# A change to a kernel

A Trainium2 kernel in Tile for eight cores. Each change is traced through the code before it is run; then its result is given, and at the end why.

## The inputs

From the reference program:

~~~python
D_MODEL = 1024
BATCH = 1
SEQ = 128
DEPTH = 1
DEC_BATCH = 1
DEC_SEQ = 1024
PAST_LEN = 128
GRID_W = 64
N_HEADS = 4
QK_DIM = 64
V_DIM = 2 * QK_DIM
ATTN_W = N_HEADS * V_DIM
CONV_CH = D_MODEL // 2
DW_WIDTH = 31
D_FF = 2816
FFN_DW_WIDTH = 3
ROPE_THETA = 10000.0
EPS = 1e-6
Q_BLOCK = 128
N_MOD = 6
IN_COLS = 3 * ATTN_W + 2 * CONV_CH + 2 * D_MODEL
kernel_name = 'hybrid_diffattn_conformer_diffusion_step'
_first_inputs = setup_float32
_narrow_inputs = setup_float32
~~~

The reference program's inputs, by name, type and shape, before any split over the cores:

~~~text
x_prompt: bfloat16 [1, 128, 1024]
x_sample: bfloat16 [1, 1024, 1024]
cache_k: bfloat16 [1, 1, 128, 4, 128]
cache_v: bfloat16 [1, 1, 128, 4, 128]
c: bfloat16 [1, 1024]
c_ctx: bfloat16 [1024]
w_ada: bfloat16 [1, 1024, 6144]
b_ada: bfloat16 [1, 6144]
w_norm1: bfloat16 [1, 1024]
w_in: bfloat16 [1, 1024, 4608]
lambda_q1: bfloat16 [1, 64]
lambda_k1: bfloat16 [1, 64]
lambda_q2: bfloat16 [1, 64]
lambda_k2: bfloat16 [1, 64]
w_head_norm: bfloat16 [1, 128]
w_attn_proj: bfloat16 [1, 512, 1024]
w_conv_dw: bfloat16 [1, 31, 512]
conv_ln_g: bfloat16 [1, 512]
conv_ln_b: bfloat16 [1, 512]
w_conv_proj: bfloat16 [1, 512, 1024]
w_out: bfloat16 [1, 1024, 1024]
w_norm2: bfloat16 [1, 1024]
w_up: bfloat16 [1, 1024, 5632]
w_ffn_dw: bfloat16 [1, 3, 5632]
w_down: bfloat16 [1, 2816, 1024]
w_final_norm: bfloat16 [1024]
~~~

## The kernel

This version passes the check below. Parts that the changes do not touch are left out, as marked.

~~~python
import numpy as np
import concourse.bass as bass
import concourse.tile as tile
from concourse import mybir
from concourse.libnrt import PhysicalAddress, logical_to_physical_core_id
from concourse.kernels.custom_comms.operand import get_peer_info
F32 = mybir.dt.float32
F16 = mybir.dt.float16
BF16 = mybir.dt.bfloat16
I32 = mybir.dt.int32
ACT = mybir.ActivationFunctionType
ALU = mybir.AluOpType
AX = mybir.AxisListType
EN = mybir.EngineType
NCORE = 8
P = 128
D = 1024
KD = 8
H = 4
FF = 2816
NFB = 22
INC = 4608
EPS = 1e-6
RG = [list(range(NCORE))]
def input_shard_spec():
    return {}
def _rope_tables():
    T = 1024
    rows = T // 64
    row = np.repeat(np.arange(rows, dtype=np.float32), 64)
    col = np.tile(np.arange(64, dtype=np.float32), rows)
# ... lines 32 to 40 left out
def _consts():
    m = np.zeros((P, P), np.float32)
    for p in range(P):
        m[p ^ 16, p] = 1.0
    return m
def _core_consts():
    m = np.zeros((8, P, 8), np.float32)
    for r in range(8):
        m[r, :, 4] = float(r > 0)
        m[r, :, 5] = float(r < 7)
    return m.reshape(8 * P, 8)
def _to_rank(arm, r):
    log = arm.logical - arm.logical % 8 + r
    dst = PhysicalAddress.from_phys(logical_to_physical_core_id(log, arm.node_id_4), node_id=arm.pa.node_id)
    return dst, get_peer_info(arm.pa, dst)
def _from_ranks(arm):
    n = 0
    for r in range(8):
        src, _ = _to_rank(arm, r)
        n += bin(get_peer_info(src, arm.pa).peer_dma_mask).count("1")
    return n
def kernel(tc, ins, outs):
# ... lines 63 to 66 left out
    y_p, y_s, new_k, new_v = outs
# ... lines 68 to 72 left out
    with contextlib.ExitStack() as es:
# ... lines 74 to 85 left out
        def bank(dt=F32, n=None, name="pb"):
            return ps.tile([P, n or (512 if dt == F32 else 1024)], dt, tag="pb", name=name)
        def bank2(dt=F32, name="S"):
            return psA.tile([P, 1024 if dt == F32 else 2048], dt, tag="S", name=name)
        M = tc.manual_schedule(engines={EN.PE, EN.Activation, EN.DVE, EN.Pool, EN.SP})
        M.__enter__()
        vec1 = sE.tile([49, P], BF16, name="vec1")
        vec2 = sE.tile([P, P], BF16, name="vec2")
        vec3 = sE.tile([P, P], BF16, name="vec3")
# ... lines 95 to 100 left out
        wz = sE.tile([P, 512], BF16, name="wz")
        nc.vector.memset(wz[:], 0.0)
        epst = sb.tile([P, 1], F32, name="epst")
        nc.vector.memset(epst[:], EPS)
        dum = sb.tile([P, 4], F32, name="dum")
# ... lines 106 to 108 left out
        pid = nc.partition_id()
# ... lines 110 to 113 left out
        def wdma(out, in_):
            d = nc.sync.dma_start(out=out, in_=in_)
            if len(wq) >= 3:
                tc.add_manual_dep(d.ins, wq[-3].ins.name, mybir.DependencyInfo(mybir.DependencyClass.Sync, mybir.DependencyReason.DATA), reason="short DMA queue")
            wq.append(d)
            return d
        wa1_t = wp.tile([P, 4096], BF16, tag="w", name="wa1")
        wa1 = wa1_t[:, 0:2048].rearrange("p (k c) -> p k c", k=KD)
        wdma(wa1, w_ada.rearrange("(k p) c -> p k c", p=P)[:, :, bass.ds(pid * 256, 256)])
        xt = sE.tile([P, D], BF16, name="xt")
        nc.sync.dma_start(out=xt[:], in_=xs[bass.ds(pid * 128, 128), :])
        ba = sb.tile([1, 768], BF16, name="ba")
        nc.scalar.dma_start(out=ba[:, 0:256], in_=b_ada[:, bass.ds(pid * 256, 256)])
        xp = sE.tile([16, D], BF16, name="xp")
        nc.scalar.dma_start(out=xp[:], in_=xpr[bass.ds(pid * 16, 16), :])
        def wload(src):
            k = src.shape[0] // P
            t = wp.tile([P, 4096], BF16, tag="w", name="wt")
            v = t[:, 0:k * src.shape[1]].rearrange("p (k c) -> p k c", k=k)
            s = src.rearrange("(k p) c -> p k c", p=P)
            for i in range(2):
                wdma(v[:, i * k // 2:(i + 1) * k // 2, :], s[:, i * k // 2:(i + 1) * k // 2, :])
            return v
        W = {}
        def wmain(nm):
            c0 = {"q": 0, "k": 512, "v": 1024, "u0": 1536, "u1": 2048, "g0": 2560, "g1": 3072, "g2": 3584, "g3": 4096}[nm]
            W[nm] = wload(w_in[:, c0:c0 + 512])
        nc.sync.dma_start(out=vec2[0:124, :], in_=cdw)
        rotf = sE.tile([P, P], F32, name="rotf")
        nc.sync.dma_start(out=rotf[:], in_=const_d[:, :])
        rope = sE.tile([P, 2, P], F32, name="rope")
        nc.sync.dma_start(out=rope[:].rearrange("p a b -> p (a b)"), in_=rope_d[bass.ds(pid * 128, 128), :])
        xh = sE.tile([60, D], BF16, name="xh")
# ... lines 147 to 154 left out
        corec = sb.tile([P, 8], F32, name="corec")
        nc.sync.dma_start(out=corec[:], in_=core_d[bass.ds(pid * 128, 128), :])
        ck = sE.tile([P, 512], BF16, name="ck")
        nc.sync.dma_start(out=ck[:], in_=ins["cache_k"][0, 0].rearrange("t h d -> t (h d)"))
        cvv = sA.tile([P, 512], BF16, name="cvv")
        nc.sync.dma_start(out=cvv[:], in_=ins["cache_v"][0, 0].rearrange("t h d -> t (h d)"))
        lamt = sE.tile([P, 4, 64], BF16, name="lamt")
# ... lines 162 to 165 left out
        idb = sb.tile([P, P], BF16, name="idb")
        onesb = sb.tile([P, P], BF16, name="onesb")
        nc.gpsimd.memset(onesb[:], 1.0)
        nc.gpsimd.affine_select(out=idb[:], in_=onesb[:], pattern=[[-1, P]], compare_op=ALU.is_equal, fill=0.0, base=0, channel_multiplier=1)
        one2 = sb.tile([1, 2], BF16, name="one2")
        nc.vector.memset(one2[:], 1.0)
        ssx = sb.tile([P, 3], F32, name="ssx")
        nc.vector.memset(ssx[:], 1.0)
        onesk = sb.tile([P, P], BF16, name="onesk")
        nc.vector.memset(onesk[:], 1.0 / 1024)
        ones5 = sb.tile([P, P], F16, name="ones5")
        nc.vector.memset(ones5[:], 1.0 / 512)
        ones5b = sb.tile([P, P], BF16, name="ones5b")
        nc.vector.memset(ones5b[:], 1.0 / 512)
        id16 = sb.tile([P, P], F16, name="id16")
        nc.vector.tensor_copy(out=id16[:], in_=idb[:])
        eye16 = sb.tile([16, 16], F32, name="eye16")
        nc.vector.tensor_copy(out=eye16[:], in_=idb[0:16, 0:16])
        mhalf = sb.tile([P, 1], F32, name="mhalf")
        nc.vector.memset(mhalf[:], -0.5)
        def newton(x, shape, pool, nm):
            y = pool.tile(shape, F32, name=nm + "y")
            t = pool.tile(shape, F32, name=nm + "t")
            xm = pool.tile(shape, F32, name=nm + "m")
            nc.vector.tensor_scalar(out=y[:].bitcast(I32), in0=x.bitcast(I32), scalar1=-0.5, scalar2=1597463007.0, op0=ALU.mult, op1=ALU.add)
            nc.vector.tensor_scalar(out=xm[:], in0=x, scalar1=-0.5, scalar2=None, op0=ALU.mult)
            for _ in range(2):
                nc.vector.tensor_tensor(t[:], y[:], xm[:], op=ALU.mult)
                nc.vector.tensor_tensor(t[:], t[:], y[:], op=ALU.mult)
                nc.vector.scalar_tensor_tensor(y[:], t[:], 1.5, y[:], op0=ALU.add, op1=ALU.mult)
            return y
        def rsq(out, x, eps):
            if eps:
                nc.vector.tensor_scalar(out=out, in0=x, scalar1=eps, scalar2=None, op0=ALU.add)
                x = out
            nc.gpsimd.tensor_tensor(out, x, mhalf[0:out.shape[0], :].to_broadcast([out.shape[0], out.shape[-1]]), op=ALU.pow)
        def ada(wa, bslice, n):
            mp = bank()
            for k in range(KD):
                nc.tensor.matmul(mp[0:2, 0:n], lhsT=sc[:, k, :], rhs=wa[:, k, :], start=(k == 0), stop=False)
            nc.tensor.matmul(mp[0:2, 0:n], lhsT=one2[:], rhs=bslice, start=False, stop=True)
            return mp
        def warm(n):
            wb = bank()
            for i in range(n):
                nc.tensor.matmul(wb[:], lhsT=wz[:, 0:P], rhs=wz[:], start=True, stop=True)
        def modT(src, nch):
            mps = bank()
            for c in range(nch):
                nc.tensor.matmul(mps[:, c * 16:c * 16 + 16], lhsT=src[:, c * P:(c + 1) * P], rhs=eye16[:], start=True, stop=True)
            return mps
        all2 = sA.tile([16, 512], F32, name="all2")
        mine2 = sA.tile([2, 512], F32, name="mine2")
        vT = sb.tile([P, 49], F32, name="vT")
        cT = vT[:, 0:16]
        wn1, wn2, wfn = vT[:, 16:24], vT[:, 24:32], vT[:, 32:40]
        hn = vT[:, 48:49]
        junk_t = sE.tile([P, 4, P], F32, tag="t1", name="junk")
        junk = junk_t[:].rearrange("p a b -> p (a b)").bitcast(BF16)
        junk2_t = sE.tile([P, 4, P], F32, tag="t2", name="junk2")
        junk2 = junk2_t[:].rearrange("p a b -> p (a b)").bitcast(BF16)
        xn = sE.tile([P, D], F16, tag="xn", name="xn")
        xpn = sE.tile([16, D], F16, name="xpn")
        qz = sA.tile([P, 2, H, 144], F16, name="qz")
        with tc.collective(replica_groups=RG, shared_outs=[all2[:]], sems=1) as cc:
            warm(6)
            tp = bank(BF16)
            nc.tensor.transpose(tp[:, 0:24], vec1[0:24, :], idb[0:24, 0:24])
            nc.vector.tensor_copy(out=vT[:, 0:24], in_=tp[:, 0:24])
            tcn = sb.tile([P, 16], F32, name="tcn")
            nc.scalar.activation(tcn[:], cT, ACT.Tanh, scale=0.5)
            sc2 = sb.tile([P, 16], F32, name="sc2")
            nc.vector.scalar_tensor_tensor(sc2[:], tcn[:], 1.0, cT, op0=ALU.add, op1=ALU.mult)
            sc = sb.tile([P, KD, 2], F16, name="sc")
            nc.vector.tensor_scalar(out=sc[:].rearrange("p k j -> p j k"), in0=sc2[:].rearrange("p (j k) -> p j k", j=2),
                                    scalar1=0.5, scalar2=None, op0=ALU.mult)
            warm(4)
            mp1 = ada(wa1, ba[:, 0:256], 256)
            sent = nc.vector.tensor_copy(out=mine2[:, 0:256], in_=mp1[0:2, 0:256])
            tc.add_manual_dep(hold1.ins, sent.ins.name, mybir.DependencyInfo(mybir.DependencyClass.Sync, mybir.DependencyReason.DATA), reason="exchange first")
            inc = cc.remote_dma_broadcast_einops(all2[:, 0:256], mine2[:, 0:256], remote_sem=cc.sems[0], repeat="R p f -> S (R p) f")
            cc.wait_inc(cc.sems[0], inc, acquire=[all2[:, 0:256]])
        nc.scalar.activation(junk, xt[:], ACT.Square, accum_out=ssx[:, 0:1])
        nc.scalar.activation(junk2[0:16, :], xp[:], ACT.Square, accum_out=ssx[0:16, 1:2])
# ... lines 250 to 253 left out
        nc.scalar.dma_start(out=vec3[:], in_=fdw[0:128, :])
        nc.scalar.dma_start(out=ba[:, 256:768], in_=b_ada[:, bass.ds(pid * 512 + 2048, 512)])
        rx = sb.tile([P, 3], F32, name="rx")
        for j in range(2):
            rsq(rx[:, j:j + 1], ssx[:, j:j + 1], D * EPS)
            src, dst, n = ((xt, xn, P), (xp, xpn, 16))[j]
            for hf in range(2):
                fs = slice(hf * 512, hf * 512 + 512)
                nc.vector.tensor_scalar(out=dst[:, fs], in0=src[:, fs], scalar1=rx[0:n, j:j + 1], scalar2=32.0, op0=ALU.mult, op1=ALU.mult)
        nc.gpsimd.memset(qz[64:128, 0, :, :], 0.0)
        nc.gpsimd.memset(qz[0:64, 1, :, :], 0.0)
        warm(5)
        xnT = sE.tile([P, KD, 144], F16, name="xnT")
        xnTp = [bank(F16) for _ in range(2)]
        for kk in range(KD):
            nc.tensor.transpose(xnTp[kk // 4][:, kk % 4 * 144:kk % 4 * 144 + 128], xn[:, kk * P:(kk + 1) * P], id16[:])
        warm(2)
        for kk in range(KD):
            nc.tensor.transpose(xnTp[kk // 4][:, kk % 4 * 144 + 128:kk % 4 * 144 + 144], xpn[:, kk * P:(kk + 1) * P], id16[0:16, 0:16])
        nc.vector.tensor_copy(out=xnT[:, 0:4, :], in_=xnTp[0][:, 0:576].rearrange("p (k t) -> p k t", k=4))
        nc.scalar.copy(xnT[:, 4:8, :], xnTp[1][:, 0:576].rearrange("p (k t) -> p k t", k=4))
        diags = {}
        def mkdiag(blk):
            diag = wk.tile([P, 31, P], BF16, tag="diag", bufs=3, name="diag")
            for a, b in ((0, 11), (11, 21), (21, 31)):
                nc.gpsimd.affine_select(out=diag[:, a:b, :], in_=cvwv[:, blk, a:b].unsqueeze(2).to_broadcast([P, b - a, P]),
                                        pattern=[[0, b - a], [-1, P]], compare_op=ALU.is_equal, fill=0.0, base=0, channel_multiplier=1)
            diags[blk] = diag
        warm(2)
        rotm = sA.tile([P, P], F16, name="rotm")
        nc.vector.tensor_copy(out=rotm[:], in_=rotf[:])
        m1p = modT(all2, 2)
        mod1 = sb.tile([P, 2, 8, 2], F32, name="mod1")
        nc.vector.tensor_copy(out=mod1[:].rearrange("p a (r c) j -> p c (a r) j", c=2), in_=m1p[:, 0:32].rearrange("p (c r j) -> p c r j", c=2, r=8))
        A1 = sb.tile([P, 8, 2], F32, name="A1")
        nc.vector.scalar_tensor_tensor(A1[:], mod1[:, 1, :, :], 1.0, wn1.unsqueeze(2).to_broadcast([P, 8, 2]), op0=ALU.add, op1=ALU.mult)
        warm(3)
        h1T = sA.tile([P, KD, 144], F16, name="h1T")
        h1U = sA.tile([P, KD, 204], F16, name="h1U")
        hp_ = sE.tile([P, KD, 16], F32, name="hp_")
        nc.gpsimd.tensor_tensor(hp_[:], xnT[:, :, 128:144], A1[:, :, 1].unsqueeze(2).to_broadcast([P, KD, 16]), op=ALU.mult)
        nc.gpsimd.tensor_tensor(h1T[:, :, 128:144], hp_[:], mod1[:, 0, :, 1].unsqueeze(2).to_broadcast([P, KD, 16]), op=ALU.add)
        for kk in range(KD):
            if kk in (2, 5, 7):
                nc.scalar.activation(h1T[:, kk, 0:128], xnT[:, kk, 0:128], ACT.Identity, scale=A1[:, kk, 0:1], bias=mod1[:, 0, kk, 0:1])
            else:
                nc.vector.tensor_scalar(out=h1T[:, kk, 0:128], in0=xnT[:, kk, 0:128], scalar1=A1[:, kk, 0:1], scalar2=mod1[:, 0, kk, 0:1],
# ... lines 301 to 303 left out
        tpc = bank(BF16)
        nc.tensor.transpose(tpc[:, 0:124], vec2[0:124, :], idb[0:124, 0:124])
        cvwb = sA.tile([P, 124], BF16, name="cvwb")
        cvwv = cvwb[:].rearrange("p (j b) -> p b j", b=4)
        def proj(w, c, h, dst):
            for kk in range(KD):
                nc.tensor.matmul(dst, lhsT=w[:, kk, c * P:(c + 1) * P], rhs=h[:, kk, :], start=(kk == 0), stop=(kk == KD - 1))
        kmsg = sA.tile([P, 576], F16, name="kmsg")
        vmsg = sA.tile([P, 512], F16, name="vmsg")
        vpm = sA.tile([16, 512], F16, name="vpm")
        cosb = rope[:, 0, :].unsqueeze(1).to_broadcast([P, 4, P])
        sinb = rope[:, 1, :].unsqueeze(1).to_broadcast([P, 4, P])
        def qk(nm, filler=None):
            scl = 0.125 if nm == "q" else 1.0
            pre = sE.tile([P, 4, P], F16, tag="pre", name="pre")
            t1 = sE.tile([P, 4, P], F32, tag="t1", name="t1")
            t2 = sE.tile([P, 4, P], F32, tag="t2", name="t2")
            o2 = kmsg[:, 512:576].rearrange("p (h t) -> p h t", h=H)
            for hp in range(2):
# ... lines 323 to 326 left out
                pv = pt[:, 0:288].rearrange("p (b t) -> p b t", b=2)
                nc.scalar.activation(pre[:, hs, :], pv[:, :, 0:128], ACT.Copy, scale=scl)
                if nm == "k":
                    nc.scalar.activation(o2[:, hs, :], pv[:, :, 128:144], ACT.Copy, scale=scl)
                else:
                    for br in range(2):
                        rr = slice(br * 64, br * 64 + 64)
                        nc.scalar.activation(qz[rr, br, hs, 128:144], pv[rr, :, 128:144], ACT.Copy, scale=scl)
                nc.vector.scalar_tensor_tensor(t1[:, hs, :], pv[:, :, 0:128], scl, cosb[:, 0:2, :], op0=ALU.mult, op1=ALU.mult)
            for hp in range(2):
# ... lines 337 to 349 left out
        kva = sA.tile([P, NCORE, 576], F16, name="kva")
        vva = sA.tile([P, NCORE, 512], F16, name="vva")
        vpa = sA.tile([P, 512], F16, name="vpa")
        with tc.collective(replica_groups=RG, shared_outs=[kva[:], vva[:], vpa[:]], sems=3) as cc:
            vt = bank()
            def vpart(a, b):
                for kk in range(a, b):
                    nc.tensor.matmul(vt[:], lhsT=h1T[:, kk, 0:128], rhs=W["v"][:, kk, :], start=(kk == 0), stop=(kk == KD - 1))
            ksent = qk("k", lambda hp: vpart(0, 1) if hp == 0 else vpart(1, 3))
            tc.add_manual_dep(wq[hold3].ins, ksent.ins.name, mybir.DependencyInfo(mybir.DependencyClass.Sync, mybir.DependencyReason.DATA), reason="exchange first")
            i1 = cc.remote_dma_broadcast_einops(kva[:], kmsg[:], remote_sem=cc.sems[0], repeat="R p f -> S p R f")
            vpart(3, 8)
            kready = nc.scalar.copy(vmsg[:], vt[:])
            i3 = cc.remote_dma_broadcast_einops(vva[:], vmsg[:], remote_sem=cc.sems[2], repeat="R p f -> S p R f")
            nc.vector.tensor_scalar(out=cvwb[:], in0=tpc[:, 0:124], scalar1=0.5, scalar2=None, op0=ALU.mult)
            nc.vector.tensor_copy(out=h1U[:, :, 15:143], in_=h1T[:, :, 0:128])
            nc.vector.tensor_copy(out=h1U[:, :, 173:189], in_=h1T[:, :, 128:144])
            xhn = sE.tile([60, D], F16, name="xhn")
            nc.vector.tensor_scalar(out=xhn[:], in0=xh[:], scalar1=rx[0:60, 2:3], scalar2=32.0, op0=ALU.mult, op1=ALU.mult)
            vt2 = bank()
            for kk in range(KD):
                nc.tensor.matmul(vt2[0:16, :], lhsT=h1T[:, kk, 128:144], rhs=W["v"][:, kk, :], start=(kk == 0), stop=(kk == KD - 1))
            nc.scalar.copy(vpm[:], vt2[0:16, :])
            i2 = cc.remote_dma_broadcast_einops(vpa[:], vpm[:], remote_sem=cc.sems[1], repeat="R p f -> S (R p) f")
            cc.wait_inc(cc.sems[0], i1, acquire=[kva[:]])
            cc.wait_inc(cc.sems[2], i3, acquire=[vva[:]])
            cc.wait_inc(cc.sems[1], i2, acquire=[vpa[:]])
        mkdiag(0)
        mkdiag(1)
        xhT = sE.tile([P, 480], F16, name="xhT")
        xhTp = bank(F16)
        for kk in range(KD):
            nc.tensor.transpose(xhTp[:, kk * 60:kk * 60 + 60], xhn[:, kk * P:(kk + 1) * P], id16[0:60, 0:60])
        nc.scalar.copy(xhT[:], xhTp[:, 0:480])
        hm_t = sE.tile([P, 4, P], F32, name="hm")
        hm = hm_t[:].rearrange("p a b -> p (a b)")[:, 0:480].rearrange("p (k j t) -> p k j t", k=KD, j=2)
# ... lines 386 to 391 left out
        lp = sE.tile([P, 2, 64], F32, name="lp")
        nc.vector.tensor_tensor(lp[:], lamt[:].rearrange("p (a b) c -> p a b c", b=2)[:, :, 0, :],
                                lamt[:].rearrange("p (a b) c -> p a b c", b=2)[:, :, 1, :], op=ALU.mult)
        ls = sb.tile([P, 2], F32, name="ls")
        nc.vector.tensor_reduce(ls[:], lp[:], axis=AX.X, op=ALU.add)
        le = sb.tile([P, 2], F32, name="le")
        nc.scalar.activation(le[:], ls[:], ACT.Exp)
        nlam = sb.tile([P, 1], F32, name="nlam")
        nc.vector.scalar_tensor_tensor(nlam[:], le[:, 1:2], -0.2, le[:, 0:1], op0=ALU.add, op1=ALU.subtract)
        ckT = sA.tile([P, 512], BF16, name="ckT")
        tpk = bank(BF16)
        for h in range(H):
            nc.tensor.transpose(tpk[:, h * P:(h + 1) * P], ck[:, h * P:(h + 1) * P], idb[:])
        nc.scalar.copy(ckT[:], tpk[:, 0:512])
        xT = sb.tile([P, KD, 144], BF16, name="xT")
        def xT_tr(g):
            t = bank(BF16)
            for k in range(4):
                kk = g * 4 + k
                nc.tensor.transpose(t[:, k * 144:k * 144 + 128], xt[:, kk * P:(kk + 1) * P], idb[:])
                nc.tensor.transpose(t[:, k * 144 + 128:k * 144 + 144], xp[:, kk * P:(kk + 1) * P], idb[0:16, 0:16])
            nc.scalar.copy(xT[:, g * 4:(g + 1) * 4, :], t[:, 0:576].rearrange("p (k t) -> p k t", k=4))
        hold2 = len(wq)
        wmain("u0")
        tc.add_manual_dep(wq[hold2].ins, kready.ins.name, mybir.DependencyInfo(mybir.DependencyClass.Sync, mybir.DependencyReason.DATA), reason="exchange first")
        wmain("g0")
        wa2 = wload(w_ada[:, bass.ds(pid * 512 + 2048, 512)])
        wmain("g1")
        wmain("g2")
        wmain("g3")
        qk("q", xT_tr)
        tp2 = bank(BF16)
        nc.tensor.transpose(tp2[:, 0:128], vec2[:], idb[:])
        nc.tensor.transpose(tp2[:, 128:256], vec3[:], idb[:])
        nc.tensor.transpose(tp2[:, 256:305], vec1[0:49, :], idb[0:49, 0:49])
        nc.vector.tensor_copy(out=vT[:, 24:49], in_=tp2[:, 280:305])
        fwv = sb.tile([P, 132], F32, name="fwv")
        nc.vector.tensor_copy(out=fwv[:, 0:128], in_=tp2[:, 128:256])
        nc.vector.tensor_copy(out=fwv[:, 128:132], in_=tp2[:, 124:128])
        hn8 = sb.tile([P, 1], F32, name="hn8")
        nc.vector.tensor_scalar(out=hn8[:], in0=hn, scalar1=0.8, scalar2=None, op0=ALU.mult)
        lnh = sb.tile([P, 8], F32, name="lnh")
        nc.vector.tensor_scalar(out=lnh[:], in0=vT[:, 40:48], scalar1=0.5, scalar2=None, op0=ALU.mult)
        sC = sA.tile([P, 8, P], F32, name="sC")
        mxC = sb.tile([P, 8], F32, name="mxC")
        for g in range(2):
            scp = bank()
            for i in range(4):
                h, br = (g * 4 + i) // 2, i % 2
                nc.tensor.matmul(scp[:, i * P:(i + 1) * P], lhsT=qz[:, br, h, 0:128], rhs=ckT[:, h * P:(h + 1) * P], start=True, stop=True)
            nc.scalar.copy(sC[:, g * 4:g * 4 + 4, :].rearrange("p a b -> p (a b)"), scp[:])
            nc.vector.tensor_reduce(mxC[:, g * 4:g * 4 + 4], sC[:, g * 4:g * 4 + 4, :], axis=AX.X, op=ALU.max)
        sEc.__exit__(None, None, None)
        es_t = tc.sbuf_pool(name="sT", bufs=1, reuse_waits="tile")
        sT = es_t.__enter__()
        glu = sA.tile([P, 4, 204], BF16, name="glu")
        thu = {}
        def u_gate(hp):
            u2 = bank()
            for b in range(2):
                proj(W["u1"], hp * 2 + b, h1U, u2[:, b * 204:(b + 1) * 204])
            th = sA.tile([P, 408], F16, name="th%d" % hp)
            nc.scalar.activation(th[:], u2[:, 0:408], ACT.Tanh, scale=0.5)
            thu[hp] = th
        st = {}
        oS = sA.tile([P, 5, P], F32, name="oS")
        r1s = sb.tile([P, 5], F32, name="r1s")
        kpv = kva[:, :, 512:576].rearrange("p r (h t) -> p r h t", h=H)
        def combine(h, s1, s2, p1, p2, out):
            cf = wk.tile([P, 2], F32, tag="cf", name="cf")
            nc.vector.reciprocal(r1s[:, h:h + 1], s1)
            nc.vector.reciprocal(cf[:, 0:1], s2)
            nc.vector.scalar_tensor_tensor(cf[:, 1:2], s1, cf[:, 0:1], nlam[:], op0=ALU.mult, op1=ALU.mult)
            nc.vector.scalar_tensor_tensor(out, p2, cf[:, 1:2], p1, op0=ALU.mult, op1=ALU.add)
        def prompt_scores():
# ... lines 467 to 471 left out
            nmx = sb.tile([P, 2], F32, name="pnmx")
            nc.vector.tensor_reduce(nmx[:], sp[:, 0:256].rearrange("p (b t) -> p b t", b=2), axis=AX.X, op=ALU.max, negate=True)
            pp = sA.tile([P, 2, P], F32, name="ppr")
            sm = sb.tile([P, 2], F32, name="psm")
            for br in range(2):
                nc.scalar.activation(pp[:, br, :], sp[:, br * 128:br * 128 + 128], ACT.Exp, bias=nmx[:, br:br + 1], accum_out=sm[:, br:br + 1])
            return pp, sm
        def prompt_comb(pp, sm):
            ap_ = sA.tile([P, P], BF16, name="ap_")
            combine(0, sm[:, 0:1], sm[:, 1:2], pp[:, 0, :], pp[:, 1, :], ap_[:])
            st["ap"] = ap_
        def prompt_tr():
            ap_ = st["ap"]
            apt = bank(BF16)
            nc.tensor.transpose(apt[:, 0:P], ap_[:], idb[:])
            apT = sA.tile([P, P], BF16, name="apT")
            nc.scalar.copy(apT[:], apt[:, 0:P])
            st["apT"] = apT
        def prompt_av():
            apT = st["apT"]
            opp = bank(name="opp")
            for h in range(H):
                nc.tensor.matmul(opp[h * 32:(h + 1) * 32, 0:P], lhsT=apT[:, h * 32:(h + 1) * 32], rhs=vpa[:, h * P:(h + 1) * P],
                                 start=True, stop=True, tile_position=(0, h * 32))
            nc.scalar.copy(oS[:, 0, :], opp[:, 0:P])
        def scores(h, br):
            q_l = qz[:, br, h, 0:128]
            S = bank2()
# ... lines 500 to 502 left out
            mx = wk.tile([P, 4], F32, tag="mx", name="mx")
            nc.vector.tensor_reduce(mx[:, 1:2], S[:], axis=AX.X, op=ALU.max)
            nc.vector.tensor_scalar(out=mx[:, 2:3], in0=mx[:, 1:2], scalar1=mxC[:, i:i + 1], scalar2=-1.0, op0=ALU.max, op1=ALU.mult)
            pr = sT.tile([P, 1152], F32, tag="pr%d" % br, bufs=2 - br, name="pr")
            sm = wk.tile([P, 3], F32, tag="sm%d" % br, name="sm")
            nc.scalar.activation(pr[:, 0:1024], S[:], ACT.Exp, bias=mx[:, 2:3], accum_out=sm[:, 0:1])
            nc.scalar.activation(pr[:, 1024:1152], sC[:, i, :], ACT.Exp, bias=mx[:, 2:3], accum_out=sm[:, 1:2])
            st[h, br] = (pr, sm)
        def comb(h):
            aa = sT.tile([P, 1152], BF16, tag="aa", name="aa")
            (p1, s1), (p2, s2) = st[h, 0], st[h, 1]
            for sm in (s1, s2):
                nc.vector.tensor_tensor(sm[:, 2:3], sm[:, 0:1], sm[:, 1:2], op=ALU.add)
            combine(1 + h, s1[:, 2:3], s2[:, 2:3], p1[:], p2[:], aa[:])
            st["aa", h] = aa
        def tr(h):
            aa = st["aa", h]
            aT = sT.tile([P, 1152], BF16, tag="aT", bufs=2, name="aT")
            for (c0, c1) in ((0, 5), (5, 9)):
                at = bank(BF16)
                for c in range(c0, c1):
                    nc.tensor.transpose(at[:, (c - c0) * P:(c - c0 + 1) * P], aa[:, c * P:(c + 1) * P], idb[:])
                nc.scalar.copy(aT[:, c0 * P:c1 * P], at[:, 0:(c1 - c0) * P])
            st["aT", h] = aT
        def avm(h):
            aT = st["aT", h]
            op_ = bank(name="opsum")
            for c in range(9):
                rhs = vva[:, c, h * P:(h + 1) * P] if c < 8 else cvv[:, h * P:(h + 1) * P]
                nc.tensor.matmul(op_[:, 0:P], lhsT=aT[:, c * P:(c + 1) * P], rhs=rhs, start=(c == 0), stop=(c == 8))
            nc.scalar.copy(oS[:, 1 + h, :], op_[:, 0:P])
        tg = sb.tile([P, 16, 144], F16, name="tg")
        def gates(g):
            for gi in range(g * 4, g * 4 + 4, 2):
                gp = bank()
                for b in range(2):
                    proj(W["g%d" % g], (gi + b) % 4, h1T, gp[:, b * 144:(b + 1) * 144])
                nc.scalar.activation(tg[:, gi:gi + 2, :].rearrange("p a b -> p (a b)"), gp[:, 0:288], ACT.Tanh, scale=0.5)
        def u_lin(hp):
            u1 = bank()
            for b in range(2):
                proj(W["u0"], hp * 2 + b, h1U, u1[:, b * 204:(b + 1) * 204])
            nc.vector.scalar_tensor_tensor(glu[:, hp * 2:hp * 2 + 2, :].rearrange("p a b -> p (a b)"), thu[hp][:], 1.0, u1[:, 0:408],
                                           op0=ALU.add, op1=ALU.mult)
            for (d0, mcol) in ((0, 4), (143, 5), (158, 4), (189, 5)):
                nc.gpsimd.tensor_scalar(out=glu[:, hp * 2:hp * 2 + 2, d0:d0 + 15], in0=glu[:, hp * 2:hp * 2 + 2, d0:d0 + 15],
                                        scalar1=corec[:, mcol:mcol + 1], scalar2=None, op0=ALU.mult)
        cv = sA.tile([P, 4, 144], F16, name="cv")
        def conv(blk):
            cp = bank()
            for j in range(31):
                nc.tensor.matmul(cp[:, 0:174], lhsT=diags[blk][:, j, :], rhs=glu[:, blk, j:j + 174], start=(j == 0), stop=(j == 30))
            nc.scalar.copy(cv[:, blk, 0:128], cp[:, 0:128])
            nc.scalar.copy(cv[:, blk, 128:144], cp[:, 158:174])
        cd = sA.tile([P, 4, 144], F32, name="cd")
        cvs = sA.tile([P, 4, 144], BF16, name="cvs")
        def ln_mean():
            mu = bank()
            for blk in range(4):
                nc.tensor.matmul(mu[:, 0:144], lhsT=ones5[:], rhs=cv[:, blk, :], start=(blk == 0), stop=(blk == 3))
            nc.vector.tensor_tensor(cd[:], cv[:], mu[:, 0:144].unsqueeze(1).to_broadcast([P, 4, 144]), op=ALU.subtract)
            csq = sA.tile([P, 4, 144], BF16, name="csq")
            nc.scalar.activation(csq[:], cd[:], ACT.Square)
            return csq
        def ln_var(csq):
            va = bank()
            for blk in range(4):
                nc.tensor.matmul(va[:, 0:144], lhsT=ones5b[:], rhs=csq[:, blk, :], start=(blk == 0), stop=(blk == 3))
            vas = sA.tile([P, 144], F32, name="vas")
            nc.scalar.activation(vas[:], va[:, 0:144], ACT.Identity, bias=epst[:])
            rl = newton(vas[:], [P, 144], sA, "rl")
            nc.vector.tensor_tensor(cd[:], cd[:], rl[:].unsqueeze(1).to_broadcast([P, 4, 144]), op=ALU.mult)
            tz = sA.tile([P, 4, 144], F16, name="tz")
            for blk in range(4):
                nc.scalar.activation(tz[:, blk, :], cd[:, blk, :], ACT.Tanh, scale=lnh[:, blk:blk + 1], bias=lnh[:, 4 + blk:5 + blk])
            for blk in range(4):
                nc.vector.tensor_scalar(out=cd[:, blk, :], in0=cd[:, blk, :], scalar1=lnh[:, blk:blk + 1], scalar2=lnh[:, 4 + blk:5 + blk], op0=ALU.mult, op1=ALU.add)
            nc.vector.scalar_tensor_tensor(cvs[:], tz[:], 1.0, cd[:], op0=ALU.add, op1=ALU.mult)
        wcp = wload(ins["w_conv_proj"][0])
        wap = wload(ins["w_attn_proj"][0])
        m2 = sA.tile([P, KD, 144], BF16, name="m2")
        def conv_proj():
            for gi in range(0, 8, 2):
                cp = bank()
                for b in range(2):
                    for k in range(4):
                        nc.tensor.matmul(cp[:, b * 144:(b + 1) * 144], lhsT=wcp[:, k, (gi + b) * P:(gi + b + 1) * P], rhs=cvs[:, k, :],
                                         start=(k == 0), stop=(k == 3))
                nc.vector.scalar_tensor_tensor(m2[:, gi:gi + 2, :].rearrange("p a b -> p (a b)"), tg[:, 8 + gi:10 + gi, :].rearrange("p a b -> p (a b)"), 1.0,
                                               cp[:, 0:288], op0=ALU.add, op1=ALU.mult)
        def ada2():
            with tc.collective(replica_groups=RG, shared_outs=[all2[:]], sems=1) as cc:
                mp2 = ada(wa2, ba[:, 256:768], 512)
                nc.vector.tensor_copy(out=mine2[:], in_=mp2[0:2, :])
                inc = cc.remote_dma_broadcast_einops(all2[:], mine2[:], remote_sem=cc.sems[0], repeat="R p f -> S (R p) f")
                cc.wait_inc(cc.sems[0], inc, acquire=[all2[:]])
        mod2 = sb.tile([P, 4, 8, 2], F32, name="mod2")
        A2 = sb.tile([P, 8, 2], F32, name="A2")
        G1 = sb.tile([P, 8, 2], F32, name="G1")
        halm = sb.tile([P, 2, 8, 4], F32, name="halm")
        def ada2_vec():
            m2p = modT(all2, 4)
            nc.vector.tensor_copy(out=mod2[:].rearrange("p a (r c) j -> p c (a r) j", c=4), in_=m2p[:, 0:64].rearrange("p (c r j) -> p c r j", c=4, r=8))
            nc.vector.scalar_tensor_tensor(A2[:], mod2[:, 2, :, :], 1.0, wn2.unsqueeze(2).to_broadcast([P, 8, 2]), op0=ALU.add, op1=ALU.mult)
            nc.vector.tensor_scalar(out=G1[:], in0=mod2[:, 0, :, :], scalar1=0.5, scalar2=None, op0=ALU.mult)
            for i, src in enumerate((A2[:], mod2[:, 1, :, :])):
                nc.vector.tensor_tensor(halm[:, i, :, :].rearrange("p k (j s) -> p k j s", j=2), src.unsqueeze(3).to_broadcast([P, 8, 2, 2]),
                                        corec[:, 4:6].unsqueeze(1).unsqueeze(1).to_broadcast([P, 8, 2, 2]), op=ALU.mult)
        on = sA.tile([P, 5, P], BF16, name="on")
        def onorm(a, b):
            n = b - a
            nm = "n%d" % a
            def t(shape, name):
                return sA.tile(shape, F32, name=name + nm)
            om = t([P, n], "om")
            nc.vector.tensor_reduce(om[:], oS[:, a:b, :], axis=AX.X, op=ALU.max, apply_absolute_value=True)
            oi = t([P, n], "oi")
            nc.vector.tensor_scalar(out=oi[:], in0=om[:], scalar1=1e-15, scalar2=None, op0=ALU.max)
            nc.vector.reciprocal(oi[:], oi[:])
            on0 = t([P, n, P], "on0")
            nc.vector.tensor_tensor(on0[:], oS[:, a:b, :], oi[:].unsqueeze(2).to_broadcast([P, n, P]), op=ALU.mult)
# ... lines 624 to 626 left out
            nc.vector.tensor_tensor(om[:], om[:], r1s[:, a:b], op=ALU.mult)
            nc.vector.tensor_scalar(out=om[:], in0=om[:], scalar1=1e-15, scalar2=None, op0=ALU.max)
            im = t([P, n], "im")
            nc.vector.reciprocal(im[:], om[:])
            oe = t([P, 2, n], "oe")
            nc.vector.scalar_tensor_tensor(oe[:, 0, :], im[:], EPS, im[:], op0=ALU.mult, op1=ALU.mult)
            nc.vector.scalar_tensor_tensor(oe[:, 0, :], oss[:], 1.0 / P, oe[:, 0, :], op0=ALU.mult, op1=ALU.add)
            nc.vector.tensor_scalar(out=oe[:, 1, :], in0=oss[:], scalar1=1e-30, scalar2=None, op0=ALU.max)
            orq = t([P, 2, n], "orq")
            rsq(orq[:].rearrange("p a b -> p (a b)"), oe[:].rearrange("p a b -> p (a b)"), 0.0)
# ... lines 637 to 686 left out
        oT = sb.tile([P, H, 144], BF16, name="oT")
        ot = bank(BF16)
        for h in range(5):
            nc.tensor.transpose(ot[:, h * P:(h + 1) * P], on[:, h, :], idb[:])
        nc.vector.tensor_scalar(out=oT[:, :, 0:128], in0=ot[:, 128:640].rearrange("p (h t) -> p h t", h=H), scalar1=hn8[:], scalar2=None, op0=ALU.mult)
        nc.vector.tensor_scalar(out=oT[:, :, 128:144], in0=ot[:, 0:128].rearrange("p (h t) -> p h t", h=H)[:, :, 16:32], scalar1=hn8[:],
                                scalar2=None, op0=ALU.mult)
        wo = [wload(ins["w_out"][0][:, i * 512:(i + 1) * 512]) for i in range(2)]
        mT = sb.tile([P, KD, 144], BF16, name="mT")
        for gi in range(0, 8, 2):
# ... lines 697 to 701 left out
            m1 = wk.tile([P, 288], F32, tag="m1", name="m1")
            nc.vector.scalar_tensor_tensor(m1[:], tg[:, gi:2 + gi, :].rearrange("p a b -> p (a b)"), 1.0, ap2[:, 0:288], op0=ALU.add, op1=ALU.mult)
            nc.vector.tensor_tensor(mT[:, gi:gi + 2, :].rearrange("p a b -> p (a b)"), m1[:], m2[:, gi:gi + 2, :].rearrange("p a b -> p (a b)"), op=ALU.add)
        nc.scalar.activation(dum[:, 1:2], epst[:], ACT.Sqrt)
        M.__exit__(None, None, None)
        nkp = bank(F16)
        kpc = sA.tile([P, H, P], F16, name="kpc")
# ... lines 709 to 711 left out
        nk = sA.tile([P, 512], BF16, name="nk")
        nc.scalar.copy(nk[:], nkp[:, 0:512])
        nv = sA.tile([P, 512], BF16, name="nv")
        nc.gpsimd.tensor_copy(out=nv[:], in_=vpa[:])
        nc.scalar.dma_start(out=new_k[0, 0].rearrange("t h d -> t (h d)"), in_=nk[:])
        nc.scalar.dma_start(out=new_v[0, 0].rearrange("t h d -> t (h d)"), in_=nv[:])
        es_t.__exit__(None, None, None)
        sAc.__exit__(None, None, None)
        wkA.__exit__(None, None, None)
        psAc.__exit__(None, None, None)
        psc.__exit__(None, None, None)
        ps5 = es.enter_context(tc.psum_pool(name="ps5", bufs=8, reuse_waits="tile"))
        def bank(dt=F32, n=None, name="pc"):
            return ps5.tile([P, n or (512 if dt == F32 else 1024)], dt, tag="pc", name=name)
        wk = es.enter_context(tc.sbuf_pool(name="wkB", bufs=5, reuse_waits="tile"))
        sB = es.enter_context(tc.sbuf_pool(name="sB", bufs=1, reuse_waits="tile"))
        x1 = sB.tile([P, KD, 144], F32, name="x1")
        sq1 = sB.tile([P, KD, 144], BF16, name="sq1")
        he = sB.tile([P, 4, KD], F32, name="he")
        hall = sB.tile([P, NCORE, 32], F32, name="hall")
        h2T = sB.tile([P, KD, 148], BF16, name="h2T")
        hcc = es.enter_context(contextlib.ExitStack())
        cc = hcc.enter_context(tc.collective(replica_groups=RG, shared_outs=[hall[:]], sems=1))
        for gi in range(0, 8, 2):
            pt = bank()
            for b in range(2):
                blk = gi + b
                for kk in range(KD):
                    nc.tensor.matmul(pt[:, b * 144:(b + 1) * 144], lhsT=wo[blk // 4][:, kk, (blk % 4) * P:(blk % 4 + 1) * P], rhs=mT[:, kk, :],
                                     start=(kk == 0), stop=(kk == KD - 1))
            for b in range(2):
                blk = gi + b
                for j, (lo, hi) in enumerate(((0, 128), (128, 144))):
                    nc.vector.scalar_tensor_tensor(x1[:, blk, lo:hi], pt[:, b * 144 + lo:b * 144 + hi], G1[:, blk, j:j + 1], xT[:, blk, lo:hi],
                                                   op0=ALU.mult, op1=ALU.add)
            nc.scalar.activation(sq1[:, gi:gi + 2, :], x1[:, gi:gi + 2, :], ACT.Square)
        nc.vector.tensor_copy(out=he[:, 0:2, :].rearrange("p j k -> p k j"), in_=x1[:, :, 0:128:127])
        nc.vector.tensor_copy(out=he[:, 2:4, :].rearrange("p j k -> p k j"), in_=x1[:, :, 128:144:15])
        s2 = bank()
        for kk in range(KD):
            nc.tensor.matmul(s2[:, 0:144], lhsT=onesk[:], rhs=sq1[:, kk, :], start=(kk == 0), stop=(kk == KD - 1))
        r2 = sb.tile([P, 144], F32, name="r2")
        r2s = sb.tile([P, 144], F32, name="r2s")
        nc.scalar.activation(r2s[:], s2[:, 0:144], ACT.Sqrt, bias=epst[:])
        nc.scalar.activation(dum[:, 2:3], r2s[:, 0:1], ACT.Silu)
        r2e = sb.tile([P, 4], F32, name="r2e")
        nc.vector.reciprocal(r2e[:, 0:2], r2s[:, 0:128:127])
        nc.vector.reciprocal(r2e[:, 2:4], r2s[:, 128:144:15])
        hen = sB.tile([P, 4, KD], F32, name="hen")
        hsent = nc.vector.tensor_tensor(hen[:], he[:], r2e[:].unsqueeze(2).to_broadcast([P, 4, KD]), op=ALU.mult)
        inc = cc.remote_dma_broadcast_einops(hall[:], hen[:].rearrange("p j k -> p (j k)"), remote_sem=cc.sems[0], repeat="R p f -> S p R f")
        nc.vector.reciprocal(r2[:], r2s[:])
        hx = sB.tile([P, KD, 144], F32, name="hx")
        r2b = r2[:].unsqueeze(1).to_broadcast([P, 2, 144])
        for g in range(4):
            nc.vector.tensor_tensor(hx[:, g * 2:g * 2 + 2, :], x1[:, g * 2:g * 2 + 2, :], r2b, op=ALU.mult)
        for kk in range(KD):
            if kk < 5:
                nc.scalar.activation(h2T[:, kk, 1:129], hx[:, kk, 0:128], ACT.Identity, scale=A2[:, kk, 0:1], bias=mod2[:, 1, kk, 0:1])
            else:
                nc.vector.tensor_scalar(out=h2T[:, kk, 1:129], in0=hx[:, kk, 0:128], scalar1=A2[:, kk, 0:1], scalar2=mod2[:, 1, kk, 0:1],
                                        op0=ALU.mult, op1=ALU.add)
        hpx = sb.tile([P, KD, 16], F32, name="hpx")
        nc.vector.tensor_tensor(hpx[:], hx[:, :, 128:144], A2[:, :, 1].unsqueeze(2).to_broadcast([P, KD, 16]), op=ALU.mult)
        nc.vector.tensor_tensor(h2T[:, :, 131:147], hpx[:], mod2[:, 1, :, 1].unsqueeze(2).to_broadcast([P, KD, 16]), op=ALU.add)
        cc.wait_inc(cc.sems[0], inc, acquire=[hall[:]])
        hcc.close()
        hs = sB.tile([P, KD, 4], F32, name="hs")
        for i, (nb, j) in enumerate(((lm, 1), (rm, 0), (lm, 3), (rm, 2))):
            nc.vector.tensor_tensor(hs[:, :, i], hall[:, bass.ds(nb, 1), j * 8:(j + 1) * 8].rearrange("p r k -> p (r k)"), halm[:, 0, :, i], op=ALU.mult)
        nc.vector.tensor_tensor(h2T[:, :, 0:130:129], hs[:, :, 0:2], halm[:, 1, :, 0:2], op=ALU.add)
        nc.vector.tensor_tensor(h2T[:, :, 130:148:17], hs[:, :, 2:4], halm[:, 1, :, 2:4], op=ALU.add)
        w_up = ins["w_up"][0]
        w_dn = ins["w_down"][0]
        act = sB.tile([P, NFB, 144], BF16, name="act")
        GRP = 2
        for g in range(NFB // GRP):
            wu_t = wp.tile([P, 4096], BF16, tag="w", name="wu")
            wu = wu_t[:].rearrange("p (k c) -> p k c", k=KD)
            for half in range(2):
                d = wdma(out=wu[:, :, half * 256:(half + 1) * 256],
                         in_=w_up[:, half * FF + g * 256:half * FF + (g + 1) * 256].rearrange("(k p) c -> p k c", p=P))
                if g == 7 and half == 0:
                    tc.add_manual_dep(d.ins, hsent.ins.name, mybir.DependencyInfo(mybir.DependencyClass.Sync, mybir.DependencyReason.DATA), reason="exchange first")
            cvd = wk.tile([P, 2, 2, 146], F32, tag="cvd", name="cvd")
            for half in range(2):
                up = bank()
                for b in range(GRP):
                    for kk in range(KD):
                        nc.tensor.matmul(up[:, b * 148:(b + 1) * 148], lhsT=wu[:, kk, half * 256 + b * P:half * 256 + (b + 1) * P], rhs=h2T[:, kk, :],
                                         start=(kk == 0), stop=(kk == KD - 1))
                for b in range(GRP):
                    blk = half * NFB + g * GRP + b
                    o = cvd[:, half, b, :]
                    nc.scalar.activation(o, up[:, b * 148 + 1:b * 148 + 147], ACT.Copy, scale=fwv[:, 44 + blk:45 + blk])
                    nc.vector.scalar_tensor_tensor(o, up[:, b * 148:b * 148 + 146], fwv[:, blk:blk + 1], o, op0=ALU.mult, op1=ALU.add)
                    nc.vector.scalar_tensor_tensor(o, up[:, b * 148 + 2:b * 148 + 148], fwv[:, 88 + blk:89 + blk], o, op0=ALU.mult, op1=ALU.add)
            si = wk.tile([P, 2, 146], F32, tag="si", name="si")
            nc.scalar.activation(si[:], cvd[:, 0, :, :], ACT.Silu)
            nc.gpsimd.tensor_tensor(act[:, g * 2:g * 2 + 2, 0:128], si[:, :, 0:128], cvd[:, 1, :, 0:128], op=ALU.mult)
            nc.gpsimd.tensor_tensor(act[:, g * 2:g * 2 + 2, 128:144], si[:, :, 130:146], cvd[:, 1, :, 130:146], op=ALU.mult)
        wd = []
        for i in range(6):
            k0 = i * 4
            k1 = min(NFB, k0 + 4)
            wd.append(wload(w_dn[k0 * P:k1 * P, :]))
        x2w = sB.tile([P, KD, 144], BF16, name="x2w")
        sq2 = sB.tile([P, KD, 144], BF16, name="sq2")
        for bp in range(4):
            dp = bank(name="dp")
            for b in range(2):
                blk = bp * 2 + b
                for k in range(NFB):
                    nc.tensor.matmul(dp[:, b * 144:(b + 1) * 144], lhsT=wd[k // 4][:, k % 4, blk * P:(blk + 1) * P], rhs=act[:, k, :],
                                     start=(k == 0), stop=(k == NFB - 1))
            for b in range(2):
                blk = bp * 2 + b
                for j, (lo, hi) in enumerate(((0, 128), (128, 144))):
                    nc.vector.scalar_tensor_tensor(x1[:, blk, lo:hi], dp[:, b * 144 + lo:b * 144 + hi], mod2[:, 3, blk, j:j + 1], x1[:, blk, lo:hi],
                                                   op0=ALU.mult, op1=ALU.add)
                nc.scalar.activation(sq2[:, blk, :], x1[:, blk, :], ACT.Square)
                nc.scalar.activation(x2w[:, blk, :], x1[:, blk, :], ACT.Copy, scale=wfn[:, blk:blk + 1])
        s3 = bank()
        for kk in range(KD):
            nc.tensor.matmul(s3[:, 0:1], lhsT=sq2[:, kk, 0:128], rhs=onesk[:, 0:1], start=(kk == 0), stop=(kk == KD - 1))
        for kk in range(KD):
            nc.tensor.matmul(s3[0:16, 1:2], lhsT=sq2[:, kk, 128:144], rhs=onesk[:, 0:1], start=(kk == 0), stop=(kk == KD - 1))
        r3 = sb.tile([P, 2], F32, name="r3")
        nc.scalar.activation(r3[:, 0:1], s3[:, 0:1], ACT.Sqrt, bias=epst[:])
        nc.scalar.activation(r3[0:16, 1:2], s3[0:16, 1:2], ACT.Sqrt, bias=epst[0:16, :])
        nc.vector.reciprocal(r3[:, 0:1], r3[:, 0:1])
        nc.vector.reciprocal(r3[0:16, 1:2], r3[0:16, 1:2])
        yt = bank(BF16)
        yt2 = bank(BF16)
        for kk in range(KD):
            nc.tensor.transpose(yt[:, kk * P:(kk + 1) * P], x2w[:, kk, 0:128], idb[:])
            nc.tensor.transpose(yt2[0:16, kk * P:(kk + 1) * P], x2w[:, kk, 128:144], idb[:])
        ym = sB.tile([P, D], BF16, name="ym")
        ypm = sB.tile([16, D], BF16, name="ypm")
        nc.vector.tensor_scalar(out=ym[:], in0=yt[:], scalar1=r3[:, 0:1], scalar2=None, op0=ALU.mult)
        nc.vector.tensor_scalar(out=ypm[:], in0=yt2[0:16, :], scalar1=r3[0:16, 1:2], scalar2=None, op0=ALU.mult)
        ya = sB.tile([P, NCORE, D], BF16, name="ya")
        ypa = sB.tile([P, D], BF16, name="ypa")
        with tc.collective(replica_groups=RG, shared_outs=[ya[:], ypa[:]], sems=2) as cc:
            for arm in tc.SwitchCoreId(engines=[EN.Pool, EN.SP, EN.Activation], n=128):
                r = arm.logical % 8
                dst, peer = _to_rank(arm, 0)
                cc.remote_dma(ypa[r * 16:(r + 1) * 16, :], ypm[:], remote_sem=cc.sems[1], pid=peer.peer_pid, routing_id=peer.peer_routing_id,
                              dma_engine_mask=peer.peer_dma_mask)
                cc.remote_dma(ya[:, r, :], ym[:], remote_sem=cc.sems[0], pid=peer.peer_pid, routing_id=peer.peer_routing_id,
                              dma_engine_mask=peer.peer_dma_mask)
                if r == 0:
                    n = _from_ranks(arm)
                    cc.wait_inc(cc.sems[1], n, acquire=[ypa[:]])
                    cc.wait_inc(cc.sems[0], n, acquire=[ya[:]])
                    nc.scalar.dma_start(out=y_p[0], in_=ypa[:])
                    nc.sync.dma_start(out=y_s[0].rearrange("(r p) d -> p r d", p=P), in_=ya[:])
~~~

## The check

Each version is built for the chip and then run in the instruction-level simulator with its race detector on. The run must end, and the outputs must be finite and agree with the reference within bounds. A version can fail by a data race, a semaphore race, a deadlock, NaN or inf, wrong values, a read of memory that it has not written, or a refusal by the build. The simulator fills memory that was never written with NaN and refuses most reads of bytes that still belong to an earlier tile. Tile gives a tile its slot at its first write; tiles of one tag take their slots in the order in which the code first writes them, while other ready work may be reordered; a deadlock over slots is found when the kernel is built.

## Change 1, to the kernel above

~~~diff
--- before.py
+++ after.py
@@ -817,7 +817,16 @@
             wd.append(wload(w_dn[k0 * P:k1 * P, :]))
         x2w = sB.tile([P, KD, 144], BF16, name="x2w")
         sq2 = sB.tile([P, KD, 144], BF16, name="sq2")
-        for bp in range(4):
+        ym = sB.tile([P, D + 2], BF16, name="ym")
+        ypm = sB.tile([16, D + 2], BF16, name="ypm")
+        ya = sB.tile([P, NCORE, D + 2], BF16, name="ya")
+        ypa = sB.tile([P, D + 2], BF16, name="ypa")
+        nc.scalar.activation(dum[:, 3:4], si[:, 0, 0:1], ACT.Sqrt, scale=0.0, bias=epst[:])
+        cc = es.enter_context(tc.collective(replica_groups=RG, shared_outs=[ya[:], ypa[:]], sems=3))
+        def to_rank0(arm, out, in_, sem):
+            _, peer = _to_rank(arm, 0)
+            cc.remote_dma(out, in_, remote_sem=cc.sems[sem], pid=peer.peer_pid, routing_id=peer.peer_routing_id, dma_engine_mask=peer.peer_dma_mask)
+        def down(bp):
             dp = bank(name="dp")
             for b in range(2):
                 blk = bp * 2 + b
@@ -829,8 +838,21 @@
                 for j, (lo, hi) in enumerate(((0, 128), (128, 144))):
                     nc.vector.scalar_tensor_tensor(x1[:, blk, lo:hi], dp[:, b * 144 + lo:b * 144 + hi], mod2[:, 3, blk, j:j + 1], x1[:, blk, lo:hi],
                                                    op0=ALU.mult, op1=ALU.add)
+                nc.scalar.activation(x2w[:, blk, :], x1[:, blk, :], ACT.Copy, scale=wfn[:, blk:blk + 1])
                 nc.scalar.activation(sq2[:, blk, :], x1[:, blk, :], ACT.Square)
-                nc.scalar.activation(x2w[:, blk, :], x1[:, blk, :], ACT.Copy, scale=wfn[:, blk:blk + 1])
+        def rows(hf):
+            yt = bank(BF16)
+            for kk in range(hf * 4, hf * 4 + 4):
+                nc.tensor.transpose(yt[:, (kk % 4) * P:(kk % 4 + 1) * P], x2w[:, kk, 0:128], idb[:])
+            nc.vector.tensor_copy(out=ym[:, hf * 512:hf * 512 + 512], in_=yt[:, 0:512])
+        down(0)
+        down(1)
+        down(2)
+        rows(0)
+        for arm in tc.SwitchCoreId(engines=[EN.Pool], n=128):
+            to_rank0(arm, ya[:, arm.logical % 8, 0:512], ym[:, 0:512], 0)
+        down(3)
+        rows(1)
         s3 = bank()
         for kk in range(KD):
             nc.tensor.matmul(s3[:, 0:1], lhsT=sq2[:, kk, 0:128], rhs=onesk[:, 0:1], start=(kk == 0), stop=(kk == KD - 1))
@@ -839,30 +861,25 @@
         r3 = sb.tile([P, 2], F32, name="r3")
         nc.scalar.activation(r3[:, 0:1], s3[:, 0:1], ACT.Sqrt, bias=epst[:])
         nc.scalar.activation(r3[0:16, 1:2], s3[0:16, 1:2], ACT.Sqrt, bias=epst[0:16, :])
-        nc.vector.reciprocal(r3[:, 0:1], r3[:, 0:1])
-        nc.vector.reciprocal(r3[0:16, 1:2], r3[0:16, 1:2])
-        yt = bank(BF16)
+        nc.vector.reciprocal(ym[:, D:D + 2].bitcast(F32), r3[:, 0:1])
+        nc.vector.reciprocal(ypm[:, D:D + 2].bitcast(F32), r3[0:16, 1:2])
         yt2 = bank(BF16)
         for kk in range(KD):
-            nc.tensor.transpose(yt[:, kk * P:(kk + 1) * P], x2w[:, kk, 0:128], idb[:])
             nc.tensor.transpose(yt2[0:16, kk * P:(kk + 1) * P], x2w[:, kk, 128:144], idb[:])
-        ym = sB.tile([P, D], BF16, name="ym")
-        ypm = sB.tile([16, D], BF16, name="ypm")
-        nc.vector.tensor_scalar(out=ym[:], in0=yt[:], scalar1=r3[:, 0:1], scalar2=None, op0=ALU.mult)
-        nc.vector.tensor_scalar(out=ypm[:], in0=yt2[0:16, :], scalar1=r3[0:16, 1:2], scalar2=None, op0=ALU.mult)
-        ya = sB.tile([P, NCORE, D], BF16, name="ya")
-        ypa = sB.tile([P, D], BF16, name="ypa")
-        with tc.collective(replica_groups=RG, shared_outs=[ya[:], ypa[:]], sems=2) as cc:
-            for arm in tc.SwitchCoreId(engines=[EN.Pool, EN.SP, EN.Activation], n=128):
-                r = arm.logical % 8
-                dst, peer = _to_rank(arm, 0)
-                cc.remote_dma(ypa[r * 16:(r + 1) * 16, :], ypm[:], remote_sem=cc.sems[1], pid=peer.peer_pid, routing_id=peer.peer_routing_id,
-                              dma_engine_mask=peer.peer_dma_mask)
-                cc.remote_dma(ya[:, r, :], ym[:], remote_sem=cc.sems[0], pid=peer.peer_pid, routing_id=peer.peer_routing_id,
-                              dma_engine_mask=peer.peer_dma_mask)
-                if r == 0:
-                    n = _from_ranks(arm)
-                    cc.wait_inc(cc.sems[1], n, acquire=[ypa[:]])
-                    cc.wait_inc(cc.sems[0], n, acquire=[ya[:]])
-                    nc.scalar.dma_start(out=y_p[0], in_=ypa[:])
-                    nc.sync.dma_start(out=y_s[0].rearrange("(r p) d -> p r d", p=P), in_=ya[:])
+        nc.scalar.copy(ypm[:, 0:D], yt2[0:16, :])
+        yo = [sB.tile([P, D], BF16, name="yo%d" % r) for r in range(NCORE)]
+        ypo = sB.tile([P, D], BF16, name="ypo")
+        for arm in tc.SwitchCoreId(engines=[EN.Pool, EN.SP, EN.Activation, EN.DVE], n=128):
+            r = arm.logical % 8
+            to_rank0(arm, ya[:, r, 512:D + 2], ym[:, 512:D + 2], 1)
+            to_rank0(arm, ypa[r * 16:(r + 1) * 16, :], ypm[:], 2)
+            if r == 0:
+                n = _from_ranks(arm)
+                cc.wait_inc(cc.sems[0], n, acquire=[ya[:]])
+                cc.wait_inc(cc.sems[1], n, acquire=[ya[:]])
+                cc.wait_inc(cc.sems[2], n, acquire=[ypa[:]])
+                for c in range(NCORE):
+                    nc.vector.tensor_scalar(out=yo[c][:], in0=ya[:, c, 0:D], scalar1=ya[:, c, D:D + 2].bitcast(F32), scalar2=None, op0=ALU.mult)
+                    nc.sync.dma_start(out=y_s[0, c * P:(c + 1) * P, :], in_=yo[c][:])
+                nc.scalar.activation(ypo[:], ypa[:, 0:D], ACT.Copy, scale=ypa[:, D:D + 2].bitcast(F32))
+                nc.scalar.dma_start(out=y_p[0], in_=ypo[:])
~~~

### Trace

1. The diff, hunk by hunk.
- Hunk 1, tiles: `ym`, `ypm`, `ya`, `ypa` move before the down projection and grow from 1024 to 1026 BF16 columns.
- Hunk 1, `dum[:, 3:4]`: a new ScalarE Sqrt reads `si`.
- Hunk 1, collective: it opens on `es` with 3 semaphores instead of 2, and `to_rank0` wraps `cc.remote_dma`.
- Hunk 1, loop: the `bp` loop becomes `down(bp)`, tag "pc".
- Hunk 2: the Copy to `x2w` and the Square to `sq2` swap. `rows(hf)` transposes four blocks into a "pc" bank and copies 512 columns into `ym`. A Pool-only switch sends `ym[:, 0:512]` on semaphore 0 after `down(2)`.
- Hunk 3, scales: the reciprocals write F32 into the last two BF16 columns of `ym` and `ypm`, and `yt2` is copied unscaled.
- Hunk 3, sends: the rest of `ym` goes on semaphore 1 and `ypm` on semaphore 2. Rank 0 waits three times, scales into `yo0..yo7` and `ypo`, and stores.

2. Does the early Sqrt read valid bytes? `si` names the tile of g = 10, written in full by `nc.scalar.activation(si[:], cvd[:, 0, :, :], ACT.Silu)`. Its tag in `wkB` has five slots and nothing allocates another `si` later, so the slot is not reassigned. `scale=0.0` with finite input gives sqrt(1e-6). `dum` has four columns and column 3 has no printed reader. This closes.

3. Which `x2w` blocks do the transposes need? `down(0)` writes blocks 0 and 1, `down(1)` 2 and 3, `down(2)` 4 and 5, `down(3)` 6 and 7. `rows(0)` reads kk = 0..3, complete after `down(1)`. `rows(1)` reads 4..7, complete after `down(3)`. Within a half, `(kk % 4) * P` gives columns 0, 128, 256, 384; kk = 5 lands at 128 again in the second half's own bank. The copies fill `ym` 0:512 and 512:1024. The swapped Copy and Square both only read `x1`, after both `scalar_tensor_tensor` writes, so their order does not alter values.

4. PSUM slots. The order of first writes is dp0, dp1, dp2, yt, dp3, yt, s3, yt2: eight tiles of tag "pc" over `bufs=8`. Each follows earlier tiles whose readers are already in the program. Each BF16 tile is 1024 × 2 = 2048 bytes, one bank. Could a transpose clear another group's bits? The Trainium skill's PSUM page says a 2-byte transpose clears its bank's bits. The transposes have their own tiles, and `yt` and `yt2` hold no accumulation. In s3, the second group starts after the first has stopped, on column 1, as before. Nothing collides.

5. Is the F32 packed in BF16 columns aligned? A row of `ym` is 1026 × 2 = 2052 bytes and D × 2 = 2048, both multiples of 4. In `ya`, c = 0 starts at 2048, c = 3 at 3 × 2052 + 2048 = 8204, c = 7 at 16412: all divide by 4. `[P, 2]` BF16 becomes `[P, 1]` F32, contiguous in its last dimension. The SBUF page asks only that an operand start at a multiple of its element size, and that is met given 4-byte-aligned tile bases from the padded allocator. The reciprocal's output is F32, so no precision is lost there.

6. Who writes every byte sent? `ym[:, 0:512]`: `rows(0)`. `ym[:, 512:1026]`: `rows(1)` for 512 columns, then the reciprocal for two. `ypm[0:16]`: `nc.scalar.copy(ypm[:, 0:D], yt2[0:16, :])` plus its reciprocal, whose inputs `r3[:, 0:1]` and `r3[0:16, 1:2]` are both written. The early send reads a range disjoint from the later writes to `ym`, and Tile tracks accesses anyway. On rank 0, sender r fills `ya[:, r, 0:512]` and `ya[:, r, 512:1026]`; r = 0..7 covers all 1026 columns. `ypa` gets rows 0:16 through 112:128. No NaN byte is left to be read.

7. Semaphore counts. Each rank makes one transfer on each of semaphores 0, 1 and 2. `_from_ranks` sums the popcounts of the masks over eight senders, the total of one transfer per sender, so each wait of `n` needs all eight. With separate semaphores, the second half's increments cannot satisfy the first half's wait.

8. Is `ya` read too soon because the first wait acquires all of it while 512:1026 may still be arriving? The code has `cc.wait_inc(cc.sems[0], n, acquire=[ya[:]])` followed by `cc.wait_inc(cc.sems[1], n, acquire=[ya[:]])`. No instruction reads `ya` between them. The multiplies follow both, and the last acquire covers the whole tile. A race would need the acquire itself to count as an access to incoming bytes; no printed line shows that.

9. Could a sender write `ya` before rank 0's slot is ready? The collective is entered with `shared_outs=[ya[:], ypa[:]]` before `down(0)`, ahead of the first send. `hcc` was closed after its own wait, so the two collectives do not overlap. `es` unwinds last-in-first-out, so this collective closes before `sB` releases its tiles.

10. Can the switches hang? The first arm body has only a remote transfer and no `wait_inc`. Earlier Pool work, the `act` products, depends on nothing in the switch. The second body adds DVE to the engines because rank 0 runs `nc.vector.tensor_scalar`; the SP stores, the ScalarE activation and the ScalarE store are on listed engines. Other ranks send without needing anything from rank 0's waits, so no cycle forms. `remote_dma` names no engine; whether Pool alone suffices depends on it issuing from Pool, which the Pool-only list assumes and the printed code does not contradict.

11. Final operands and values. `yo[c]` is BF16 `[P, 1024]`, scaled by a `[P, 1]` F32 operand from the same partitions. `ypo` uses ACT.Copy with an AP scale, the same form as `scale=fwv[:, 44 + blk:45 + blk]`. The old result was bf16(x2w × r3); the new one copies x2w exactly, moves it and computes the same product. Sender c's rows go to `y_s[0, c * P:(c + 1) * P, :]`, matching the old `(r p)` view. Each `yo` has its own name in a one-buffer pool, so no store is overwritten.

12. Space. The growth is eight `yo` at 2048 bytes, `ypo` at 2048 and a few 4- to 32-byte widenings, about 18 KiB. The printed `sB` total is near 67 KB and comes after `sA`, `sT` and `wkA` were released; `kva`, `vva` and three `diag` buffers alone were about 41 KB of that. The `wp` buffer count is left out, so no exact total forms, but nothing points to an overflow.

13. Weighing. Coverage, counts, alignment and order all close. The riskiest new access is the multiply over `ya[:, c, 0:D]` with its scale from columns D:D+2, closed by the wait on `cc.sems[1]` that stands after the one on `cc.sems[0]`. What remains open is builder behaviour for the Pool-only switch and the repeated acquire. The forecast is a pass.

Verdict before the run: it passes the check (chance of passing: 74 in 100).

### Result

The version produced NaN or inf.

~~~text
concourse.bass_interp.WorkerFailure: Worker process crashed during simulation: 2 (exit code 1), 8 (exit code 1)
Worker 2 raised bass_rust.NonfiniteError: ym_2218 has 2 nan elements, 0.0030398832684824903%
(The other workers' errors are in this exception's `raised`, and on stderr.)
~~~

## Why change 1 failed

Another version passed the same check. Against the failing version:

~~~diff
--- before.py
+++ after.py
@@ -825,7 +825,7 @@
         cc = es.enter_context(tc.collective(replica_groups=RG, shared_outs=[ya[:], ypa[:]], sems=3))
         def to_rank0(arm, out, in_, sem):
             _, peer = _to_rank(arm, 0)
-            cc.remote_dma(out, in_, remote_sem=cc.sems[sem], pid=peer.peer_pid, routing_id=peer.peer_routing_id, dma_engine_mask=peer.peer_dma_mask)
+            cc.remote_dma(out.bitcast(I32), in_.bitcast(I32), remote_sem=cc.sems[sem], pid=peer.peer_pid, routing_id=peer.peer_routing_id, dma_engine_mask=peer.peer_dma_mask)
         def down(bp):
             dp = bank(name="dp")
             for b in range(2):
~~~

`nc.vector.reciprocal(ym[:, D:D + 2].bitcast(F32), r3[:, 0:1])` stores an F32 scale in two BF16 columns. One column holds its low 16 mantissa bits, which are arbitrary as a BF16. Where eight of them, at the BF16 exponent's place, are all ones, that half reads as NaN or inf. `to_rank0(arm, ya[:, r, 512:D + 2], ym[:, 512:D + 2], 1)` then sends the range typed BF16.

The arithmetic agrees. The send covers 128 × 514 = 65,792 elements, and 2 / 65,792 is the printed 0.0030398832684824903%. So worker 2's check covered exactly this range. The version above computes the same values and its outputs were finite and correct, so columns 512:1024 and the scales themselves are sound. The high half of a finite F32 is never NaN as a BF16, which leaves two scales' low halves. At about 1 in 256, 128 scales give about 0.5 per core. Worker 8's message is not shown.

The deciding rule follows from the message and the repair together: a tensor is tested for nonfinite values under the dtype the instruction gives it.

`out.bitcast(I32), in_.bitcast(I32)` moves the same bytes as integers; it silences the check and alters no value. The receiver reads `ya[:, c, D:D + 2].bitcast(F32)`, and the Trainium skill's DMA page calls the default operation a memcpy.

On a chip nothing is harmed by this plain copy, whose dtypes match; only the checker objects.

The trace in hindsight. Step 6 went wrong: "No NaN byte is left to be read." It asked only whether every byte had been written, and took written bytes to be finite under any dtype. Step 5 had already set out the F32 in two BF16 columns but tested only alignment and precision. The printed code showed the rest: `ym` and `ypm` are declared BF16, the reciprocals bitcast to F32, and both sends use the tiles uncast. Counting 8 × (128 + 16) = 1,152 scales at 1 in 256 gives about 4.5 expected bad halves, so a hit was near certain wherever the check looks at DMA sources.

Step 13 named the right columns but judged only the wait before rank 0's multiply, not the send.

Step 12 is loosely worded: `kva`, `vva` and the three `diag` buffers are 41,216 bytes, and its "of that" holds only for the released pools, not for the `sB` total of about 67 KB. Step 8's doubt closes, since an acquire only makes later accesses wait.

To carry over. When F32 bits are packed into columns of a BF16 tile, check the dtype of every instruction that touches those columns, DMA sends included. A BF16 view of the low half can be NaN under the simulator's finite check even though the F32 is sound.
